# Start-up reordering: parameter loads moved to the sync queue, the first weight slab split in halves, and vector constants built after the first input remainders

A Trainium2 kernel in raw Bass, reviewed for correctness before it was run.

## The reference

~~~python
import math
import jax, jax.numpy as jnp
from jax import lax
import numpy as np
D_MODEL = 1024
BATCH = 1
SEQ = 512
DEPTH = 2
CHUNK = 64
HEAD_DIM = 64
A_HEADS = 8
A_KV_HEADS = 2
A_GROUP = A_HEADS // A_KV_HEADS
A_WINDOW = 128
A_WIN_CHUNKS = A_WINDOW // CHUNK
A_Q = A_HEADS * HEAD_DIM
A_KV = A_KV_HEADS * HEAD_DIM
B_HEADS = 8
B_HEAD_SIZE = 64
B_DIM = B_HEADS * B_HEAD_SIZE
R_DECAY = 64
R_ICLR = 64
R_VRES = 32
R_GATE = 128
B_GN_EPS = 64e-5
B_IN = 3 * B_DIM + R_DECAY + R_ICLR + R_GATE
EVEN_IN = A_Q + 2 * A_KV + B_IN
EVEN_OUT = A_Q + B_DIM
C_HEADS = 8
C_QK_DIM = 64
C_V_DIM = 2 * C_QK_DIM
C_DIM = C_HEADS * C_V_DIM
C_QK_COLS = C_HEADS * 2 * C_QK_DIM
ODD_IN = 2 * C_QK_COLS + C_DIM
SUBLN_EPS = 1e-5
Q_BLOCK = 128
D_FF = 2816
CONV_W = 3
LN_EPS = 1e-5
DEEPNORM_ALPHA = (2.0 * DEPTH) ** 0.25
DEEPNORM_BETA = (8.0 * DEPTH) ** -0.25
N_EVEN = (DEPTH + 1) // 2
N_ODD = DEPTH // 2
NEG_INF = -1e30
kernel_name = 'hybrid_swa_rwkv7_diffattn_encoder'
def alibi_slopes(n_heads):
    return jnp.exp2(-8.0 * jnp.arange(1, n_heads + 1, dtype=jnp.float32) / n_heads)
def layer_norm(x, g, b):
    xf = x.astype(jnp.float32)
    mu = jnp.mean(xf, -1, keepdims=True)
    var = jnp.mean(jnp.square(xf - mu), -1, keepdims=True)
    y = (xf - mu) * lax.rsqrt(var + LN_EPS) * g.astype(jnp.float32) + b.astype(jnp.float32)
    return y.astype(x.dtype)
def token_shift(h):
    return jnp.pad(h[:, :-1], ((0, 0), (1, 0), (0, 0)))
def sliding_window_sink_attention(q, k, v, sinks):
    f32 = jnp.float32
    b, t = q.shape[:2]
    nc = t // CHUNK
    pad = (A_WIN_CHUNKS - 1) * CHUNK
    span = A_WIN_CHUNKS * CHUNK
    qc = q.astype(f32).reshape(b, nc, CHUNK, A_KV_HEADS, A_GROUP, HEAD_DIM)
    kc = jnp.pad(k.astype(f32), ((0, 0), (pad, 0), (0, 0), (0, 0))).reshape(
        b, nc + A_WIN_CHUNKS - 1, CHUNK, A_KV_HEADS, HEAD_DIM)
    vc = jnp.pad(v.astype(f32), ((0, 0), (pad, 0), (0, 0), (0, 0))).reshape(
        b, nc + A_WIN_CHUNKS - 1, CHUNK, A_KV_HEADS, HEAD_DIM)
    kb = jnp.concatenate([kc[:, w:w + nc] for w in range(A_WIN_CHUNKS)], axis=2)
    vb = jnp.concatenate([vc[:, w:w + nc] for w in range(A_WIN_CHUNKS)], axis=2)
    s = jnp.einsum('bcqkgd,bcskd->bckgqs', qc, kb) * (HEAD_DIM ** -0.5)
    dist = jnp.abs(jnp.arange(CHUNK)[:, None] + pad - jnp.arange(span)[None, :]).astype(f32)
    slopes = alibi_slopes(A_HEADS).reshape(A_KV_HEADS, A_GROUP)
    s = s - slopes[:, :, None, None] * dist
    key_pos = jnp.arange(nc)[:, None] * CHUNK - pad + jnp.arange(span)[None, :]
    s = jnp.where((key_pos >= 0)[None, :, None, None, None, :], s, NEG_INF)
    sink = sinks.astype(f32).reshape(A_KV_HEADS, A_GROUP)[None, None, :, :, None, None]
    m = jnp.maximum(jnp.max(s, -1, keepdims=True), sink)
    p = jnp.exp(s - m)
    p = p / (jnp.sum(p, -1, keepdims=True) + jnp.exp(sink - m))
    o = jnp.einsum('bckgqs,bcskd->bcqkgd', p, vb)
    return o.reshape(b, t, A_Q)
def rwkv7_scan(r, w, k, v, a, bb):
    b, t, h, n = r.shape
    def step(S, inp):
        r_t, w_t, k_t, v_t, a_t, b_t = inp
        sa = jnp.einsum('bhij,bhj->bhi', S, a_t)
        S = S * w_t[:, :, None, :] + sa[..., None] * b_t[:, :, None, :] + v_t[..., None] * k_t[:, :, None, :]
        return S, jnp.einsum('bhij,bhj->bhi', S, r_t)
    xs = tuple(jnp.moveaxis(z, 1, 0) for z in (r, w, k, v, a, bb))
    _, y = lax.scan(step, jnp.zeros((b, h, n, n), jnp.float32), xs)
    return jnp.moveaxis(y, 0, 1)
def rwkv7_time_mix(hb, mu, w0, w2, a0, a2, g2, k_k, k_a, r_k, gn_g, gn_b, v_first, vres):
    f32 = jnp.float32
    b, t, _ = hb.shape
    hs = (hb + (token_shift(hb) - hb) * mu).astype(f32)
    cuts = [B_DIM, 2 * B_DIM, 3 * B_DIM, 3 * B_DIM + R_DECAY, 3 * B_DIM + R_DECAY + R_ICLR]
    r, k, v, w_lo, a_lo, g_lo = jnp.split(hs, cuts, axis=-1)
    w = -jax.nn.softplus(-(w0.astype(f32) + jnp.tanh(w_lo) @ w2.astype(f32))) - 0.5
    decay = jnp.exp(-jnp.exp(w))
    a = jax.nn.sigmoid(a0.astype(f32) + a_lo @ a2.astype(f32))
    g = jax.nn.sigmoid(g_lo) @ g2.astype(f32)
    if vres is None:
        v_first = v
    else:
        v0, v1, v2 = vres
        v = v + (v_first - v) * jax.nn.sigmoid(v0.astype(f32) + (v @ v1.astype(f32)) @ v2.astype(f32))
    def heads(z):
        return z.reshape(b, t, B_HEADS, B_HEAD_SIZE)
    kk = heads(k * k_k.astype(f32))
    kk = kk / jnp.maximum(jnp.sqrt(jnp.sum(jnp.square(kk), -1, keepdims=True)), 1e-12)
    k = k * (1.0 + (a - 1.0) * k_a.astype(f32))
    rh, kh, vh = heads(r), heads(k), heads(v)
    y = rwkv7_scan(rh, heads(decay), kh, vh, -kk, kk * heads(a))
    mean = jnp.mean(y, -1, keepdims=True)
    var = jnp.mean(jnp.square(y - mean), -1, keepdims=True)
    y = ((y - mean) * lax.rsqrt(var + B_GN_EPS)).reshape(b, t, B_DIM) * gn_g.astype(f32) + gn_b.astype(f32)
    bonus = jnp.sum(rh * kh * r_k.astype(f32), -1, keepdims=True) * vh
    y = y + bonus.reshape(b, t, B_DIM)
    return y * g, v_first
def differential_attention(h, lam, subln_g, lam_init):
    f32 = jnp.float32
    b, t, _ = h.shape
    q = h[..., :C_QK_COLS].astype(f32).reshape(b, t, C_HEADS, 2, C_QK_DIM) * (C_QK_DIM ** -0.5)
    k = h[..., C_QK_COLS:2 * C_QK_COLS].astype(f32).reshape(b, t, C_HEADS, 2, C_QK_DIM)
    v = h[..., 2 * C_QK_COLS:].astype(f32).reshape(b, t, C_HEADS, C_V_DIM)
    lam = lam.astype(f32)
    lam_full = jnp.exp(jnp.sum(lam[0] * lam[1])) - jnp.exp(jnp.sum(lam[2] * lam[3])) + lam_init
    slopes = alibi_slopes(C_HEADS)[:, None, None, None]
    kpos = jnp.arange(t)
    nqb = t // Q_BLOCK
    q_blocks = jnp.moveaxis(q.reshape(b, nqb, Q_BLOCK, C_HEADS, 2, C_QK_DIM), 1, 0)
    starts = jnp.arange(nqb) * Q_BLOCK
    def one_block(args):
        qb, start = args
        qpos = start + jnp.arange(Q_BLOCK)
        s = jnp.einsum('bqhmd,bshmd->bhmqs', qb, k)
        s = s - slopes * jnp.abs(qpos[:, None] - kpos[None, :]).astype(f32)
        visible = (kpos[None, :] // CHUNK) <= (qpos[:, None] // CHUNK)
        p = jax.nn.softmax(jnp.where(visible, s, NEG_INF), axis=-1)
        attn = p[:, :, 0] - lam_full * p[:, :, 1]
        return jnp.einsum('bhqs,bshd->bqhd', attn, v)
    o = lax.map(one_block, (q_blocks, starts))
    o = jnp.moveaxis(o, 0, 1).reshape(b, t, C_HEADS, C_V_DIM)
    o = o * lax.rsqrt(jnp.mean(jnp.square(o), -1, keepdims=True) + SUBLN_EPS) * subln_g.astype(f32)
    return (o * (1.0 - lam_init)).reshape(b, t, C_DIM)
def conv_gated_mlp(x, w_up, conv_w, conv_b, w_down):
    h = x @ w_up
    h = lax.conv_general_dilated(h, conv_w[:, None, :], window_strides=(1,),
                                 padding=[(CONV_W - 1, 0)],
                                 dimension_numbers=('NWC', 'WIO', 'NWC'),
                                 feature_group_count=2 * D_FF) + conv_b
    u, gate = h[..., :D_FF], h[..., D_FF:]
    return (jax.nn.silu(gate) * u) @ w_down
def setup_inputs(seed: int = 0) -> dict:
    key = jax.random.key(seed)
    keys = jax.random.split(key, 32)
    count = [0]
    def nxt():
        sub = keys[count[0]]
        count[0] += 1
        return sub
    def nrm(shape, scale):
        return scale * jax.random.normal(nxt(), shape, jnp.float32)
    def unif(shape, lo, hi):
        return jax.random.uniform(nxt(), shape, jnp.float32, lo, hi)
    NV = N_EVEN - 1
    return {
        'x': nrm((BATCH, SEQ, D_MODEL), 1.0),
        'ln_g': 1.0 + nrm((DEPTH, 2, D_MODEL), 0.05),
        'ln_b': nrm((DEPTH, 2, D_MODEL), 0.02),
        'ev_w_in': nrm((N_EVEN, D_MODEL, EVEN_IN), D_MODEL ** -0.5),
        'ev_sinks': nrm((N_EVEN, A_HEADS), 1.0),
        'ev_mu': unif((N_EVEN, B_IN), 0.0, 1.0),
        'ev_w0': unif((N_EVEN, B_DIM), -5.0, 0.5),
        'ev_w2': nrm((N_EVEN, R_DECAY, B_DIM), 0.5 * R_DECAY ** -0.5),
        'ev_a0': nrm((N_EVEN, B_DIM), 0.1),
        'ev_a2': nrm((N_EVEN, R_ICLR, B_DIM), 0.5 * R_ICLR ** -0.5),
        'ev_g2': nrm((N_EVEN, R_GATE, B_DIM), R_GATE ** -0.5),
        'ev_k_k': 0.85 + nrm((N_EVEN, B_DIM), 0.05),
        'ev_k_a': 1.0 + nrm((N_EVEN, B_DIM), 0.05),
        'ev_r_k': nrm((N_EVEN, B_HEADS, B_HEAD_SIZE), 0.1),
        'ev_gn_g': 1.0 + nrm((N_EVEN, B_DIM), 0.05),
        'ev_gn_b': nrm((N_EVEN, B_DIM), 0.02),
        'ev_v0': nrm((NV, B_DIM), 0.1),
        'ev_v1': nrm((NV, B_DIM, R_VRES), B_DIM ** -0.5),
        'ev_v2': nrm((NV, R_VRES, B_DIM), 0.5 * R_VRES ** -0.5),
        'ev_w_out': nrm((N_EVEN, EVEN_OUT, D_MODEL), DEEPNORM_BETA * EVEN_OUT ** -0.5),
        'od_w_in': nrm((N_ODD, D_MODEL, ODD_IN), D_MODEL ** -0.5),
        'od_lam': nrm((N_ODD, 4, C_QK_DIM), 0.1),
        'od_subln_g': 1.0 + nrm((N_ODD, C_V_DIM), 0.05),
        'od_w_out': nrm((N_ODD, C_DIM, D_MODEL), DEEPNORM_BETA * C_DIM ** -0.5),
        'ffn_w_up': nrm((DEPTH, D_MODEL, 2 * D_FF), D_MODEL ** -0.5),
        'ffn_conv_w': nrm((DEPTH, CONV_W, 2 * D_FF), CONV_W ** -0.5),
        'ffn_conv_b': nrm((DEPTH, 2 * D_FF), 0.02),
        'ffn_w_down': nrm((DEPTH, D_FF, D_MODEL), DEEPNORM_BETA * D_FF ** -0.5),
    }
def reference(x, ln_g, ln_b, ev_w_in, ev_sinks, ev_mu, ev_w0, ev_w2, ev_a0, ev_a2, ev_g2,
              ev_k_k, ev_k_a, ev_r_k, ev_gn_g, ev_gn_b, ev_v0, ev_v1, ev_v2, ev_w_out,
              od_w_in, od_lam, od_subln_g, od_w_out,
              ffn_w_up, ffn_conv_w, ffn_conv_b, ffn_w_down):
    b, t, _ = x.shape
    v_first = None
    for i in range(DEPTH):
        if i % 2 == 0:
            e = i // 2
            h = x @ ev_w_in[e]
            qa = h[..., :A_Q].reshape(b, t, A_HEADS, HEAD_DIM)
            ka = h[..., A_Q:A_Q + A_KV].reshape(b, t, A_KV_HEADS, HEAD_DIM)
            va = h[..., A_Q + A_KV:A_Q + 2 * A_KV].reshape(b, t, A_KV_HEADS, HEAD_DIM)
            ya = sliding_window_sink_attention(qa, ka, va, ev_sinks[e])
            vres = None if e == 0 else (ev_v0[e - 1], ev_v1[e - 1], ev_v2[e - 1])
            yb, v_first = rwkv7_time_mix(h[..., A_Q + 2 * A_KV:], ev_mu[e], ev_w0[e], ev_w2[e],
                                         ev_a0[e], ev_a2[e], ev_g2[e], ev_k_k[e], ev_k_a[e],
                                         ev_r_k[e], ev_gn_g[e], ev_gn_b[e], v_first, vres)
            y = jnp.concatenate([ya, yb], axis=-1).astype(x.dtype) @ ev_w_out[e]
        else:
            o = i // 2
            lam_init = 0.8 - 0.6 * math.exp(-0.3 * i)
            yc = differential_attention(x @ od_w_in[o], od_lam[o], od_subln_g[o], lam_init)
            y = yc.astype(x.dtype) @ od_w_out[o]
        x = layer_norm(DEEPNORM_ALPHA * x + y, ln_g[i, 0], ln_b[i, 0])
        f = conv_gated_mlp(x, ffn_w_up[i], ffn_conv_w[i], ffn_conv_b[i], ffn_w_down[i])
        x = layer_norm(DEEPNORM_ALPHA * x + f, ln_g[i, 1], ln_b[i, 1])
    return x
_drawn_inputs = setup_inputs
def setup_inputs(seed=0):
    import zlib
    import numpy as np
    out = dict(_drawn_inputs(seed))
    spreads = {}
    factors = {'ev_sinks': 8.0,
     'ev_w2': 8.0,
     'ev_a0': 8.0,
     'ev_k_k': 8.0,
     'ev_k_a': 7.37,
     'ev_gn_g': 7.724,
     'ev_gn_b': 8.0,
     'od_subln_g': 5.847,
     'ffn_conv_b': 6.491}
    for name, (base, spread) in spreads.items():
        noise = np.random.default_rng([zlib.crc32(name.encode()), seed]).standard_normal(out[name].shape)
        drawn = base * np.exp(spread * noise) if base else spread * noise
        out[name] = __import__('jax').numpy.asarray(drawn.astype(out[name].dtype))
    for name, factor in factors.items():
        out[name] = (out[name] * factor).astype(out[name].dtype)
    return out
~~~

## The kernel before

This version passed the check below.

Parts that the change does not touch are left out, as marked.

~~~python
import math
from contextlib import ExitStack
import concourse.bass as bass
from concourse import mybir
ALU = mybir.AluOpType
ACT = mybir.ActivationFunctionType
F32 = mybir.dt.float32
F32R = mybir.dt.float32r
I32 = mybir.dt.int32
U8 = mybir.dt.uint8
AX_X = mybir.AxisListType.X
P = 128
SEQ = 512
NT = SEQ // P
D = 1024
KT = D // P
DEPTH = 2
HD = 64
HEADS = 8
A_Q = HEADS * HD
A_KV = 2 * HD
B_DIM = HEADS * HD
B_TILES = B_DIM // P
B0 = A_Q + 2 * A_KV
EVEN_IN = B0 + 3 * B_DIM + 256
MU_TILES = (EVEN_IN - B0) // P
C_QK = 1024
F = 2816
FT = F // P
ALPHA = (2.0 * DEPTH) ** 0.25
LN_EPS = 1e-5
GN_EPS = 64e-5
SUBLN_EPS = 1e-5
LAM_INIT = 0.8 - 0.6 * math.exp(-0.3)
MASKED = 1e30
DECAY_SCALE = -math.exp(-0.5)
SLOPES = [2.0 ** (-8.0 * (h + 1) / HEADS) for h in range(HEADS)]
SLAB = 2048
COLS = SLAB // KT
ROWS = SLAB // D
# ... lines 41 to 48 left out
W_END = W_DN1 + FT // ROWS
# ... lines 50 to 52 left out
N_CHAN = 30
N_CONV = 4 * 2 * FT
CONV_HALF = N_CONV // 2
LEVELS = 6
RW_PE = ["A0", "A1", "AV", "T0"] + [s + str(k) for k in range(1, LEVELS) for s in ("P", "D", "T")] + ["P6", "D6", "HG", "R", "Y"]
RW_DVE = ["A0", "A1"] + [f"D{k}" for k in range(1, LEVELS + 1)] + ["R", "Y"]
RW_ACT = ["AV", "T0"] + [s + str(k) for k in range(1, LEVELS) for s in ("P", "T")] + ["P6", "HG", "R"]
TOK_GROUPS = 4 * NT
GN_AFTER = (("D1", 0), ("D2", 1), ("D3", 2))
# ... lines 62 to 86 left out
def encoder(nc, x, ln_g, ln_b, ev_w_in, ev_sinks, ev_mu, ev_w0, ev_w2, ev_a0, ev_a2, ev_g2, ev_k_k, ev_k_a,
            ev_r_k, ev_gn_g, ev_gn_b, ev_w_out, od_w_in, od_lam, od_subln_g, od_w_out,
            ffn_w_up, ffn_conv_w, ffn_conv_b, ffn_w_down, out):
    with ExitStack() as ctx:
        def sb(name, shape, dt=F32, where=ctx):
            return where.enter_context(nc.sbuf_tensor(name, shape, dt))
        def sem(name):
            return ctx.enter_context(nc.semaphore(name))
        bank_pair = [ctx.enter_context(nc.psum_tensor(f"bank_pair{i}", [P, 2, 512], F32)) for i in range(4)]
# ... lines 96 to 123 left out
        A_TOK, B_TOK, K_TOK, V_TOK = range(4)
        with ExitStack() as m0:
            rw = sb("rw", [P, 4, B_TILES, SEQ], F32, m0)
            RA, RR, RB, RK = range(4)
# ... lines 128 to 196 left out
        rms = small[:, 28:32]
        neg_mean = small[:, 32:36]
        shift = small[:, 36:40]
        mv = small[:, 56:64].rearrange("p (n s) -> p n s", n=4)
        rstd = small[:, 64:68]
        gn_m = small[:, 68:76]
        gn_v = small[:, 76:84]
        cn = small[:, 84:100].rearrange("p (j n) -> p j n", j=4)
        zsc = small[:, 100:112].rearrange("p (j n) -> p j n", j=4)
        bonus = small[:, 112:144].rearrange("p (n h) -> p n h", n=4)
        lam_s = small[:, 144:148]
        maxes = small[:, 148:150]
        bn2 = sb("bn2", [P, 2, 2, 6])
        par_rows = sem("par_rows")
        par_gn = sem("par_gn")
        x_in = [sem(f"x_in{n}") for n in range(NT)]
        w_landed = [sem(f"w_landed{i}") for i in range(2)]
        hi_done = sem("hi_done")
        lo_done = sem("lo_done")
        half_slab = sem("half_slab")
        consts_pool = sem("consts_pool")
        consts_dve = sem("consts_dve")
        par_ps = sem("par_ps")
        xt_ps = sem("xt_ps")
        xt_h = sem("xt_h")
        xt_l = sem("xt_l")
        mixed = sem("mixed")
        tile0_free = sem("tile0_free")
        squashed = sem("squashed")
        va_ps = sem("va_ps")
        va_out = sem("va_out")
        a_s = sem("a_s"); a_bias = sem("a_bias"); a_max = sem("a_max"); a_exp = sem("a_exp"); a_den = sem("a_den")
        a_t = sem("a_t"); a_tout = sem("a_tout"); a_v = sem("a_v"); a_y = sem("a_y")
        c_s = sem("c_s"); c_max = sem("c_max"); c_exp = sem("c_exp"); c_p = sem("c_p")
        c_t = sem("c_t"); c_tout = sem("c_tout"); c_v = sem("c_v"); c_yout = sem("c_yout"); c_y = sem("c_y")
        c_slopes = sem("c_slopes"); c_sq = sem("c_sq"); c_rms = sem("c_rms")
        lora = sem("lora")
# ... lines 234 to 266 left out
        dve_at = sem("dve_at")
        act_at = sem("act_at")
        pool_at = sem("pool_at")
        stored = sem("stored")
        MIX_COUNT = 14
        A_ITEMS, C_ITEMS = 16, 32
        A_BANKS, C_BANKS = transposed_banks(A_ITEMS, TOK_GROUPS), transposed_banks(C_ITEMS)
        def slot(n):
            return n % 2
        def w_cols(t, n):
            return t[:, slot(n), :].rearrange("p (k c) -> p k c", k=KT)
        def w_pair(t, n):
            return t[:, slot(n), :].rearrange("p (u k c) -> p u k c", u=2, k=KT)
        def w_rows(t, n):
            return t[:, slot(n), :].rearrange("p (r c) -> p r c", r=ROWS)
        block = ctx.enter_context(nc.Block())
        @block.sync
        def _(sp):
            def load(n, first, dst, src, at=0):
                sp.dma_start(dst, src).then_inc(w_landed[slot(first)], 16)
            def raw_free(n, late=True):
                if late:
                    sp.wait_ge(lo_done, n - 1)
            in0 = ev_w_in[0].rearrange("(k p) c -> p k c", p=P)
            for s, c0 in enumerate(IN0_COLS):
                raw_free(s, s >= 2)
                for h in range(2):
                    sp.dma_start(w_cols(w_raw, s)[:, 4 * h:4 * h + 4, :], in0[:, 4 * h:4 * h + 4, c0:c0 + COLS]) \
                        .then_inc(w_landed[slot(s)], 16)
            def rows_slab(base, w, n0, i, s):
                n = base + n0 + s
                sp.wait_ge(lo_done, n - 1 + 2 * i)
                for r in range(ROWS):
                    sp.dma_start(w_rows(w_raw, n)[:, r, :], w[bass.ds((2 * i + n0 + s) * ROWS * P + r * P, P), :]) \
                        .then_inc(w_landed[slot(n)], 16)
            def out_rows(base, w):
                for s in range(KT // ROWS):
                    rows_slab(base, w, s, 0, 0)
            def up(base, w):
                wv = w.rearrange("(k p) c -> p k c", p=P)
                with sp.Fori(0, FT // 2) as i:
                    for s in range(2):
                        sp.wait_ge(lo_done, base + s - 1 + 2 * i)
                        for u in range(2):
                            sp.dma_start(w_pair(w_raw, base + s)[:, u], wv[:, :, bass.ds(i * 2 * P + s * P + u * F, P)]) \
                                .then_inc(w_landed[slot(base + s)], 16)
            def down(base, w):
                with sp.Fori(0, (FT // ROWS) // 2) as i:
                    for s in range(2):
                        rows_slab(base, w, 0, i, s)
                rows_slab(base, w, FT // ROWS - 1, 0, 0)
            out_rows(W_OUT0, ev_w_out[0])
            up(W_UP0, ffn_w_up[0])
            down(W_DN0, ffn_w_down[0])
            in1 = od_w_in[0].rearrange("(k p) c -> p k c", p=P)
            with sp.Fori(0, (W_OUT1 - W_IN1) // 2) as i:
                for s in range(2):
                    sp.wait_ge(lo_done, W_IN1 + s - 1 + 2 * i)
                    for h in range(2):
                        sp.dma_start(w_cols(w_raw, W_IN1 + s)[:, 4 * h:4 * h + 4, :],
                                     in1[:, 4 * h:4 * h + 4, bass.ds(i * 2 * COLS + s * COLS, COLS)]) \
                            .then_inc(w_landed[slot(W_IN1 + s)], 16)
            out_rows(W_OUT1, od_w_out[0])
            up(W_UP1, ffn_w_up[1])
            down(W_DN1, ffn_w_down[1])
            for n in range(NT):
                sp.wait_ge(ln_x, 3 * NT + n + 1)
                if n == NT - 1:
                    sp.wait_ge(ln_last, DEPTH * 2)
                sp.dma_start(out[0, n * P:(n + 1) * P, :], x_tok[:, n, :]).then_inc(stored, 16)
            sp.wait_ge(stored, 16 * NT)
        @block.gpsimd
        def _(pool):
            at = [0]
            def link(ins):
                at[0] += 1
                ins.then_inc(pool_at, 1)
                pool.wait_ge(pool_at, at[0])
            def split(n, i=0):
                pool.wait_ge(hi_done, n + 1 + 2 * i)
                pool.tensor_tensor(w_lo[:, slot(n), :], w_raw[:, slot(n), :], w_hi[:, slot(n), :].bitcast(F32),
                                   ALU.subtract).then_inc(lo_done, 1)
            def norm_round(l):
                gb = (ln_gb0, ln_gbf, ln_gb1, ln_gbf)[l]
                for stage, n in staggered((("scale", 0), ("add", 1))):
# ... lines 352 to 356 left out
                    else:
                        if n == 0:
                            pool.wait_ge(gb_in[l], 32)
                        pool.wait_ge(ln_mul, l * (NT + 1) + n + 1)
                        cols = slice(0, D if n < NT - 1 else D // 2)
                        pool.tensor_tensor(x_tok[:, n, cols], x_tok[:, n, cols], gb[:, 1, cols], ALU.add).then_inc(ln_x, 1)
            pool.memset(ident[:], 0.0).then_inc(pool_at, 1)
            pool.memset(headsel[:], 1.0).then_inc(pool_at, 1)
            pool.memset(headsel_t[:], 1.0).then_inc(pool_at, 1)
            pool.memset(pairsel[:], 0.0).then_inc(pool_at, 1)
            at[0] = 4
            pool.wait_ge(pool_at, 4)
            pool.affine_select(out=ident[:], in_=ident[:], compare_op=ALU.not_equal, fill=1.0, base=0,
                               pattern=[[-1, P]], channel_multiplier=1).then_inc(consts_pool, 1)
            pool.iota(iota_i[:, 0, :], [[-1, 4 * P]], base=3 * P, channel_multiplier=1).then_inc(consts_pool, 1)
            pool.iota(iota_i[:, 1, 0:P], [[1, P]], base=0, channel_multiplier=-1).then_inc(consts_pool, 1)
            pool.iota(iota_i[:, 2, 0:P], [[1, P]], base=0, channel_multiplier=0).then_inc(consts_pool, 1)
            pool.iota(iota_i[:, 3, 0:P], [[0, P]], base=0, channel_multiplier=1).then_inc(consts_pool, 1)
            link(pool.affine_select(out=headsel[:], in_=headsel[:], compare_op=ALU.is_ge, fill=0.0, base=0,
                                    pattern=[[P, B_TILES], [-HD, HEADS]], channel_multiplier=1))
            pool.affine_select(out=headsel[:], in_=headsel[:], compare_op=ALU.is_ge, fill=0.0, base=HD - 1,
                               pattern=[[-P, B_TILES], [HD, HEADS]], channel_multiplier=-1).then_inc(consts_pool, 1)
            link(pool.affine_select(out=headsel_t[:], in_=headsel_t[:], compare_op=ALU.is_ge, fill=0.0, base=0,
                                    pattern=[[P, B_TILES], [1, P]], channel_multiplier=-HD))
            pool.affine_select(out=headsel_t[:], in_=headsel_t[:], compare_op=ALU.is_ge, fill=0.0, base=HD - 1,
                               pattern=[[-P, B_TILES], [-1, P]], channel_multiplier=HD).then_inc(consts_pool, 1)
            pool.memset(pairsel[0:HD, 0:1], 1.0).then_inc(consts_pool, 1)
            pool.memset(pairsel[HD:P, 1:2], 1.0).then_inc(consts_pool, 1)
            pool.wait_ge(consts_pool, 9)
            pool.memset(half_neg[:], -0.5).then_inc(consts_pool, 1)
            pool.memset(ones_row[:], 1.0).then_inc(consts_pool, 1)
            pool.memset(zbd[:], 0.0).then_inc(consts_pool, 1)
            pool.memset(mbd[:], 0.0).then_inc(consts_pool, 1)
            for n in range(W_UP0):
                split(n)
                if n == W_OUT0 + 1:
                    pool.wait_ge(a_tout, len(A_BANKS))
                    for h in range(2):
                        pool.memset(mt[:, h], 0.0).then_inc(rw_init, 1)
                    for c in range(NT):
                        pool.wait_ge(gn_dve, 4 * c + 1)
                        pool.tensor_tensor(tok[:, A_TOK, c, :], y_tok[:], y_tok[:], ALU.mult).then_inc(gn_pool, 1)
                        pool.wait_ge(gn_dve, 4 * c + 2)
                        pool.tensor_tensor(gn_v, gn_v, half_neg[:], ALU.pow).then_inc(gn_pool, 1)
                        pool.wait_ge(gn_dve, 4 * c + 3)
                        if c == 0:
                            pool.wait_ge(par_gn, 32)
                        link(pool.tensor_tensor(y_tok[:], y_tok[:], gn_gb[:, 0, :], ALU.mult))
                        link(pool.tensor_tensor(y_tok[:], y_tok[:], gn_gb[:, 1, :], ALU.add))
                        pool.wait_ge(gn_dve, 4 * c + 4)
                        pool.tensor_tensor(y_tok[:], y_tok[:], tok[:, V_TOK, c, :], ALU.add).then_inc(gn_pool, 1)
            split(W_UP0)
            norm_round(0)
            split(W_UP0 + 1)
            with pool.Fori(0, (W_IN1 + 1 - W_UP0 - 2) // 2) as i:
                split(W_UP0 + 2, i)
                split(W_UP0 + 3, i)
            norm_round(1)
            split(W_IN1 + 1)
# ... lines 416 to 433 left out
        def _(act):
            at = [0]
            def link(ins):
                at[0] += 1
                ins.then_inc(act_at, 1)
                act.wait_ge(act_at, at[0])
            def split(n, i=0, first=False):
                act.wait_ge(w_landed[slot(n)], 32 * (n // 2 + 1) + 32 * i)
                if not first:
                    act.wait_ge(half_slab, 2 * (n - 1) + 4 * i)
                act.activation(w_hi[:, slot(n), :], w_raw[:, slot(n), :], ACT.Copy).then_inc(hi_done, 1)
            def x_high(r, n):
                if True:
                    for h in range(2):
                        act.wait_ge(xt_ps, 8 * r + 2 * n + h + 1)
                        act.activation(xt_hi[:, 4 * h:4 * h + 4, n * P:(n + 1) * P],
                                       bank[2 * n + h].rearrange("p (k t) -> p k t", k=4), ACT.Copy).then_inc(xt_h, 1)
            def norm(l):
                for stage, n in staggered((("normalise", 0), ("high", 2))):
                    if stage == "normalise":
                        act.wait_ge(ln_rstd, l * NT + n + 1)
                        for cols in column_parts(n):
                            act.activation(x_tok[:, n, cols], x_tok[:, n, cols], ACT.Identity, bias=shift[:, n:n + 1],
                                           scale=rstd[:, n:n + 1]).then_inc(ln_norm, 1)
                    elif stage == "high" and l < 3:
                        x_high(l + 1, n)
            def load_gb(l, gb):
                act.dma_start(gb[:, 0, :], ln_g[l // 2, l % 2, :].partition_broadcast(P)).then_inc(gb_in[l], 16)
                act.dma_start(gb[:, 1, :], ln_b[l // 2, l % 2, :].partition_broadcast(P)).then_inc(gb_in[l], 16)
            def attention(items, banks, tiles, s_max, s_exp, s_t, s_tout, scores, probs, negs, dens, pt, sink, target, scale, others=0):
                for now in attention_steps(items, others):
                    for kind, i in now:
# ... lines 466 to 475 left out
                        elif kind in "TYO":
                            use = banks[(kind, i)]
                            act.wait_ge(s_t, use + 1)
                            if kind == "T":
                                nb = tiles(i) // P * (2 if sink else 1)
                                act.activation(pt[:, i % 2, 0:nb * P], bank[4 + use % 2][:, 0:nb * P], ACT.Copy) \
                                    .then_inc(s_tout, 1)
                            elif kind == "O":
                                act.activation(tok[:, i // NT, i % NT, :], bank[4 + use % 2], ACT.Copy).then_inc(s_tout, 1)
                            else:
                                src = bank[4 + use % 2][:].rearrange("p (c t) -> p c t", c=4)
                                if scale is None:
                                    act.activation(target(i), src, ACT.Copy).then_inc(s_tout, 1)
                                else:
                                    act.activation(target(i), src, ACT.Copy, scale=scale).then_inc(s_tout, 1)
            act.nop().then_inc(tile1_a, 4)
            for n in range(NT):
                act.dma_start(x_tok[:, n, :], x[0, n * P:(n + 1) * P, :]).then_inc(x_in[n], 16)
            rows = [(0, R_MU, ev_mu[0].rearrange("(t p) -> t p", p=P)),
                    (0, R_A0, ev_a0[0].rearrange("(t p) -> t p", p=P)),
                    (0, R_KK, ev_k_k[0].rearrange("(t p) -> t p", p=P)),
                    (0, R_KA, ev_k_a[0].rearrange("(t p) -> t p", p=P)),
                    (0, R_RK, ev_r_k[0].rearrange("(t e) d -> t (e d)", e=2)),
                    (0, N_CHAN, od_subln_g)]
            for k, r0, src in rows:
                act.dma_start(prow[r0:r0 + src.shape[0], k, :], src).then_inc(par_rows, 16)
            n_rows = len(rows)
            for l in range(DEPTH):
                src = ffn_conv_w[l].rearrange("w (t p) -> (w t) p", p=P)
                act.dma_start(prow[0:CONV_HALF, 1 + 2 * l, :], src[0:CONV_HALF]).then_inc(par_rows, 16)
                act.dma_start(prow[0:3 * 2 * FT - CONV_HALF, 2 + 2 * l, :], src[CONV_HALF:3 * 2 * FT]).then_inc(par_rows, 16)
                act.dma_start(prow[3 * 2 * FT - CONV_HALF:CONV_HALF, 2 + 2 * l, :],
                              ffn_conv_b[l].rearrange("(t p) -> t p", p=P)).then_inc(par_rows, 16)
                n_rows += 3
            act.dma_start(w2a2[0:HD, :], ev_w2[0]).then_inc(par_rows, 16)
            act.dma_start(w2a2[HD:P, :], ev_a2[0]).then_inc(par_rows, 16)
            act.dma_start(g2[:], ev_g2[0]).then_inc(par_rows, 16)
            act.dma_start(w0_row[:], ev_w0).then_inc(par_rows, 16)
            act.dma_start(sinks[:], ev_sinks[0].partition_broadcast(P)).then_inc(par_rows, 16)
            act.dma_start(lam_in[:], od_lam[0].partition_broadcast(P)).then_inc(par_rows, 16)
            n_rows += 6
            assert n_rows == N_PARAM_DMAS
            act.dma_start(gn_gb[:, 0, :], ev_gn_g[0].partition_broadcast(P)).then_inc(par_gn, 16)
            act.dma_start(gn_gb[:, 1, :], ev_gn_b[0].partition_broadcast(P)).then_inc(par_gn, 16)
            for n in range(NT):
                x_high(0, n)
                if n == 1:
                    split(0, first=True)
            split(1, first=True)
            act.wait_ge(consts_dve, 2)
            act.activation(lam_s[:, 2:4], lam_s[:, 0:2], ACT.Exp).then_inc(squashed, 1)
            def mix_target(t):
                if t == 0:
                    return wa[:]
                if t == 1:
                    return gate_in[:]
                j, which = (t - 2) % 4, (t - 2) // 4
                return (rw[:, RK, j, :], rw[:, RR, j, :], yt0[:, 4 + j, :])[which]
            def mix_row(t):
                return 12 + t if t < 2 else (4 + t - 2, t - 6, 8 + t - 10)[(t - 2) // 4]
            act.wait_ge(consts_dve, 3)
            for s in range(W_OUT0):
                for c in range(2):
                    t = 2 * s + c
                    if t < MIX_COUNT:
                        act.wait_ge(half_slab, t + 1)
                        r = mix_row(t)
                        act.activation(mix_target(t), bank[t % 4][:], ACT.Copy, scale=one_minus[:, r:r + 1]).then_inc(mixed, 1)
                split(s + 2)
                if s == 0:
# ... lines 546 to 570 left out
            def rw_step(n, step, h):
# ... lines 572 to 580 left out
                else:
                    dst = nst[:, 2 * h:2 * h + 2, :]
                    src = bank[4 * h + 3][:, 2 * P:3 * P].rearrange("p (a c) -> p a c", a=2)
                act.activation(dst, src, ACT.Copy).then_inc(rw_act[h], 1)
                if step == "R" and n < NT - 1:
                    t_from_identity(h)
            def t_from_identity(h):
                act.activation(tt[:, h], ident[:].unsqueeze(1).to_broadcast([P, 4, P]), ACT.Copy).then_inc(tt_ident[h], 1)
            def gn_transposed(n):
                act.wait_ge(gn_ps, n + 1)
                act.activation(yt0[:, 4:8, n * P:(n + 1) * P], bank[3][:].rearrange("p (c t) -> p c t", c=4), ACT.Copy) \
                    .then_inc(gn_out, 1)
            act.wait_ge(a_tout, len(A_BANKS))
            for h in range(2):
                t_from_identity(h)
# ... lines 596 to 635 left out
            with act.Fori(0, 2) as i:
                for s in range(2):
                    for c in range(2):
                        act.wait_ge(half_slab, 2 * W_IN1 + 8 + 2 * s + c + 1 + 4 * i)
                        act.activation(kc[:, bass.ds(4 * i + 2 * s + c, 1), :].rearrange("p o t -> p (o t)"),
                                       bank[2 * s + c][:], ACT.Copy).then_inc(tile1_a, 1)
                    split(W_IN1 + 6 + s, i)
            with act.Fori(0, 2) as i:
# ... lines 644 to 657 left out
        def _(pe):
# ... lines 659 to 662 left out
            def x_transposed(r):
                for n in range(NT):
                    if r == 0:
                        pe.wait_ge(x_in[n], 16)
                    else:
                        pe.wait_ge(ln_x, (r - 1) * NT + n + 1)
# ... lines 669 to 675 left out
            def first_slab(n, r, width, columns):
                hi, lo = columns(w_hi, n), columns(w_lo, n)
                pe.wait_ge(lo_done, n + 1)
                for t in range(2):
                    pe.wait_ge(xt_l, 8 * r + 4 * (t + 1))
# ... lines 681 to 691 left out
            def column_tile(n, c, psum):
# ... lines 693 to 696 left out
                ins.then_inc(half_slab, 1)
            def row_tiles(n, i, hi, lo, first, last, f0, after_mix=None):
                pe.wait_ge(lo_done, n + 1 + 2 * i)
                turns = (2, 3, 0, 1) if after_mix else range(NT)
                order = [(r, t) for t in turns for r in range(ROWS)] if last or after_mix else \
# ... lines 702 to 761 left out
            first_slab(0, 0, lambda c: pe.wait_ge(tile0_free, c + 1), w_cols)
            pe.wait_ge(par_rows, 16 * N_PARAM_DMAS)
            pe.transpose(bank[6][:, 0:N_CHAN + 1], prow[0:N_CHAN + 1, 0, :], ident[0:N_CHAN + 1, 0:N_CHAN + 1])
            for q in range(4):
# ... lines 766 to 768 left out
            def preparation(s):
# ... lines 770 to 801 left out
                elif s == 8:
# ... lines 803 to 808 left out
                    ins.then_inc(bon_ps, 1)
            pe.wait_ge(lo_done, 2)
            for c in range(2):
                pe.wait_ge(tile0_free, 3 + c)
                column_tile(1, c, bank[2 + c])
            for s in range(2, W_OUT0):
                pe.wait_ge(lo_done, s + 1)
                for c in range(2):
                    t = 2 * s + c
# ... lines 818 to 844 left out
            attention(A_ITEMS, A_BANKS, lambda i: 1 if i < 4 else 2, a_s, a_bias, 2, None, a_exp, a_t, a_tout, a_v, a_y, a_y,
                      a_score, a_probs, a_value, lambda g: ya[:, g % 2, :], lambda i, m: bank[(i % 2) * 2 + m],
                      TOK_GROUPS)
            pe.wait_ge(a_tout, len(A_BANKS))
            def rw_step(n, step, h):
                q = bank[4 * h:4 * h + 4]
# ... lines 851 to 929 left out
            for j in range(B_TILES):
                pe.matmul(bank[4 + j][:], g2[:, j * P:(j + 1) * P], gate_in[:], start=True, stop=True).then_inc(gate_ps, 1)
            gn_transposes(NT - 1)
            pe.wait_ge(gated, B_TILES)
            out_projection(W_OUT0, yt_hi0, yt_lo0, 0)
            x_transposed(1)
            def mlp(base, layer, f0):
                first_slab(base, 2 * layer + 1, lambda u: pe.wait_ge(conv_d, layer * 5 * FT + 3 + u), w_pair)
                def up_tiles(s, i):
                    if True:
                        pe.wait_ge(lo_done, base + s + 1 + 2 * i)
                        hi, lo = w_pair(w_hi, base + s), w_pair(w_lo, base + s)
                        for u in range(2):
# ... lines 943 to 960 left out
            first_slab(W_IN1, 2, lambda c: pe.wait_ge(tile1_d, c + 1), w_cols)
            pe.wait_ge(lo_done, W_IN1 + 2)
            for c in range(2):
                pe.wait_ge(tile1_d, 3 + c)
                column_tile(W_IN1 + 1, c, bank[2 + c])
            for part in range(2):
                with pe.Fori(1 - part, 2) as i:
                    for s in range(2):
                        pe.wait_ge(lo_done, W_IN1 + 4 * part + s + 1 + 2 * i)
                        for c in range(2):
                            t = 2 * s + c
# ... lines 972 to 979 left out
            with pe.Fori(0, 2) as i:
                for s in range(2):
                    n = W_IN1 + 8 + s
                    pe.wait_ge(lo_done, n + 1 + 2 * i)
                    pe.wait_ge(tile1_d, 10 + 2 * s + 4 * i)
                    hi, lo = w_cols(w_hi, n), w_cols(w_lo, n)
# ... lines 986 to 1000 left out
            attention(C_ITEMS, C_BANKS, lambda i: i // 8 + 1, c_s, c_exp, 1,
# ... lines 1002 to 1006 left out
                      lambda g: yc[:, g % 2, :], lambda i, m: bank[(i % 2) * 2 + m])
            pe.wait_ge(c_tout, len(C_BANKS))
            out_projection(W_OUT1, yt_hi1, yt_lo1, KT + FT)
            x_transposed(3)
            mlp(W_UP1, 1, 2 * KT + FT)
        @block.vector
        def _(dve):
            at = [0]
            def link(ins):
                at[0] += 1
                ins.then_inc(dve_at, 1)
                dve.wait_ge(dve_at, at[0])
            def x_low(r, n):
                if True:
                    for h in range(2):
                        dve.wait_ge(xt_h, 8 * r + 2 * n + h + 1)
                        view = (slice(None), slice(4 * h, 4 * h + 4), slice(n * P, (n + 1) * P))
                        dve.tensor_tensor(xt_lo[view], bank[2 * n + h].rearrange("p (k t) -> p k t", k=4),
                                          xt_hi[view].bitcast(F32), ALU.subtract).then_inc(xt_l, 1)
            def norm(l):
                gb = (ln_gb0, ln_gbf, ln_gb1, ln_gbf)[l]
                for stage, n in staggered((("statistics", 0), ("gain", 1), ("low", 3))):
                    if stage == "statistics":
                        if n < NT - 1:
                            dve.wait_ge(acc_tile, (NT - 1) * l + n + 1)
                        else:
                            dve.wait_ge(half_slab, 2 * (W_UP0, W_IN1, W_UP1, W_END)[l])
                        halves = [x_tok[:, n, h * 512:(h + 1) * 512] for h in range(2)]
                        for h, xs in enumerate(halves):
                            dve.scalar_tensor_tensor(out=xs, in0=xs, scalar=ALPHA, in1=bank[2 * n + h][:],
                                                     op0=ALU.mult, op1=ALU.add).then_inc(dve_at, 1)
                        for h, xs in enumerate(halves):
                            at[0] += 1
                            dve.wait_ge(dve_at, at[0])
                            ins = dve.bn_stats(bn2[:, n % 2, h, :], xs)
                            if h == 0:
# ... lines 1043 to 1048 left out
                    elif stage == "gain":
                        if n == 0:
                            dve.wait_ge(gb_in[l], 32)
                        for part, cols in enumerate(column_parts(n)):
                            done = l * (NT + 1) + n + part + 1
                            dve.wait_ge(ln_norm, done)
                            dve.tensor_tensor(x_tok[:, n, cols], x_tok[:, n, cols], gb[:, 0, cols], ALU.mult).then_inc(ln_mul, 1)
                            if part == 1:
                                dve.wait_ge(ln_mul, done)
                                dve.tensor_tensor(x_tok[:, n, cols], x_tok[:, n, cols], gb[:, 1, cols], ALU.add) \
                                    .then_inc(ln_last, 1)
                    elif l < 3:
                        x_low(l + 1, n)
            def row_tile(src, hi, lo, f, i, s, used):
                if used is not None:
                    dve.wait_ge(half_slab, used)
                dve.tensor_copy(hi[:, s, :], src).then_inc(act_split_h, 1)
                dve.wait_ge(act_split_h, f + 1 + 2 * i)
                dve.tensor_tensor(lo[:, s, :], src, hi[:, s, :].bitcast(F32), ALU.subtract).then_inc(act_split, 1)
            def attention(items, scores, dist, s_s, s_bias, s_max, s_exp, prev, sink, slope, s_v, finish_item, finish_group,
                          others=0):
                for now in attention_steps(items, others):
                    for kind, i in now:
                        if kind == "S":
# ... lines 1073 to 1085 left out
                            if sink:
                                j = i % 4
                                link(dve.tensor_tensor(maxes, maxes, sinks[:, 2 * j:2 * j + 2], ALU.max))
                            ins = dve.tensor_scalar(neg_max[:, i % 2, :], maxes, -1.0, None, ALU.mult)
                            if sink:
                                link(ins)
                                ins = dve.tensor_tensor(sink_e[:, i % 2, :], sinks[:, 2 * j:2 * j + 2], neg_max[:, i % 2, :],
                                                        ALU.add)
                            ins.then_inc(s_max, 1)
                        elif kind == "C":
                            dve.wait_ge(s_exp, i + 1)
                            finish_item(i)
                        elif kind == "G":
                            dve.wait_ge(s_v, 4 * i + 4)
                            finish_group(i)
            dve.nop().then_inc(tile0_free, 4)
            dve.nop().then_inc(conv_d, 10)
            dve.nop().then_inc(tile1_d, 4)
            dve.wait_ge(consts_pool, 5)
            link(dve.tensor_copy(dist_f[:], iota_i[:, 0, :]))
            link(dve.scalar_tensor_tensor(out=dist_f[:], in0=dist_f[:], scalar=-1.0, in1=dist_f[:], op0=ALU.mult, op1=ALU.max))
            link(dve.tensor_copy(dist_a[:], dist_f[:, 2 * P:4 * P]))
            link(dve.memset(dist_f[0:HD, 4 * P - HD:4 * P], MASKED))
            link(dve.tensor_copy(dist_c[:], dist_f[:]))
            dve.memset(dist_a[0:HD, 0:HD], MASKED)
            dve.memset(dist_a[0:HD, 2 * P - HD:2 * P], MASKED)
            link(dve.memset(dist_a[HD:P, 0:P], MASKED))
            diff = iota_i[:, 1, 0:P]
            for q in range(4):
                link(dve.tensor_scalar(tri4[:, q, :], diff, 0.0, None, ALU.is_gt if q % 2 == 0 else ALU.is_ge))
            link(dve.tensor_scalar(ucum[:], diff, 0.0, DECAY_SCALE, ALU.is_ge, ALU.mult))
            link(dve.tensor_tensor(mask_t[:, 0, :], iota_i[:, 2, 0:P], iota_i[:, 3, 0:P], ALU.bitwise_xor))
            for k in range(LEVELS + 1):
                link(dve.tensor_scalar(mask_t[:, 1, :], mask_t[:, 0, :], k, None, ALU.logical_shift_right))
                link(dve.scalar_tensor_tensor(out=merge[:, k, :], in0=mask_t[:, 1, :], scalar=1.0, in1=tri4[:, 0, :],
                                              op0=ALU.is_equal, op1=ALU.mult))
            for n in range(NT):
                x_low(0, n)
            dve.wait_ge(par_ps, 1)
            link(dve.tensor_copy(chan[:], bank[6][:, 0:N_CHAN]))
            link(dve.tensor_scalar(one_minus[:], chan[:], -1.0, 1.0, ALU.mult, ALU.add))
            link(dve.tensor_scalar(sub_g[:], bank[6][:, N_CHAN:N_CHAN + 1], 1.0 - LAM_INIT, None, ALU.mult))
            dve.tensor_copy(conv[:].rearrange("p l c -> p (l c)"), bank[7][:, 0:DEPTH * N_CONV]).then_inc(consts_dve, 1)
            lam = lam_in[:].rearrange("p (a b) d -> p a b d", b=2)
            link(dve.tensor_tensor(lam_in[:, 0:4:2, :], lam[:, :, 0, :], lam[:, :, 1, :], ALU.mult))
            dve.tensor_reduce(lam_s[:, 0:2], lam_in[:, 0:4:2, :], AX_X, ALU.add).then_inc(consts_dve, 1)
            dve.wait_ge(squashed, 1)
            link(dve.memset(lam_c[:, 0:1], 1.0))
            dve.scalar_tensor_tensor(out=lam_c[:, 1:2], in0=lam_s[:, 3:4], scalar=-LAM_INIT, in1=lam_s[:, 2:3],
                                     op0=ALU.add, op1=ALU.subtract).then_inc(consts_dve, 1)
            def mix_target(t):
                if t == 0:
                    return wa[:]
                if t == 1:
                    return gate_in[:]
                j, which = (t - 2) % 4, (t - 2) // 4
# ... lines 1142 to 1150 left out
            def key_squares():
                for j in range(B_TILES):
                    dve.wait_ge(tile0_free, 4 + 2 + j + 1)
                    link(dve.tensor_scalar(rw[:, RA, j, :], rw[:, RK, j, :], chan[:, R_KK + j:R_KK + j + 1], None, ALU.mult))
                    dve.tensor_tensor(sq[:, j, :], rw[:, RA, j, :], rw[:, RA, j, :], ALU.mult).then_inc(kk_sq, 1)
            def centre_decays():
                for j in range(B_TILES):
# ... lines 1158 to 1162 left out
                    dve.tensor_tensor(epos[:, j, :, 1:P + 1], ls, cn[:, j, :].unsqueeze(2).to_broadcast([P, NT, P]),
                                      ALU.subtract).then_inc(centred, 1)
                dve.tensor_tensor(zsc, cn[:, :, 0:NT - 1], cn[:, :, 1:NT], ALU.add).then_inc(centred, 1)
            def scaled(j):
                c = lambda r: (chan[:, r + j:r + j + 1])
                A, K, KK, R = rw[:, RB, j, :], rw[:, RK, j, :], rw[:, RA, j, :], rw[:, RR, j, :]
# ... lines 1169 to 1387 left out
            attention(C_ITEMS, c_scores, None, c_s, None, c_max, c_exp, None, False, None, c_v,
                      c_item, c_group)
            dve.wait_ge(c_tout, len(C_BANKS))
            out_projection(W_OUT1, yt1, yt_hi1, yt_lo1, KT + FT)
            norm(2)
            mlp(W_UP1, 1, 2 * KT + FT)
            norm(3)
N_PARAM_DMAS = 18
_INS = ['x', 'ln_g', 'ln_b', 'ev_w_in', 'ev_sinks', 'ev_mu', 'ev_w0', 'ev_w2', 'ev_a0', 'ev_a2', 'ev_g2', 'ev_k_k', 'ev_k_a',
        'ev_r_k', 'ev_gn_g', 'ev_gn_b', 'ev_w_out', 'od_w_in', 'od_lam', 'od_subln_g', 'od_w_out',
        'ffn_w_up', 'ffn_conv_w', 'ffn_conv_b', 'ffn_w_down']
_OUTS = [((1, SEQ, D), 'float32')]
def kernel(**inputs):
# ... lines 1401 to 1406 left out
    for name in _INS:
        a = _np.ascontiguousarray(inputs[name])
        arrays[f"in_{name}_dram"] = a
        args.append(nc.dram_tensor(f"in_{name}_dram", a.shape, _mybir.dt.from_np(a.dtype), kind="ExternalInput").ap())
    for i, (shape, dtype) in enumerate(_OUTS):
        dt = _mybir.dt.from_np(_np.dtype(dtype))
        args.append(nc.dram_tensor(f"out_{i}_dram", shape, dt, kind="ExternalOutput").ap())
# ... lines 1414 to 1417 left out
~~~

## The change

The change shortens the path to the first matmul. The small parameter loads leave the scalar engine's queue and go out from the sync queue after weight slabs 0 and 1, and slab 1 waits until input tile 2 has landed. Slab 0 is rounded and subtracted in two halves, so the Pool engine can start on the first half while the scalar engine handles the next input tile. The vector engine computes the first input remainders before it builds the triangular masks, the cumulative-sum matrix and the merge masks.

~~~diff
--- before.py
+++ after.py
@@ -211,8 +211,9 @@
         par_gn = sem("par_gn")
         x_in = [sem(f"x_in{n}") for n in range(NT)]
         w_landed = [sem(f"w_landed{i}") for i in range(2)]
         hi_done = sem("hi_done")
+        first_half_hi = sem("first_half_hi")
         lo_done = sem("lo_done")
         half_slab = sem("half_slab")
         consts_pool = sem("consts_pool")
         consts_dve = sem("consts_dve")
@@ -281,16 +282,43 @@
             return t[:, slot(n), :].rearrange("p (r c) -> p r c", r=ROWS)
         block = ctx.enter_context(nc.Block())
         @block.sync
         def _(sp):
-            def load(n, first, dst, src, at=0):
-                sp.dma_start(dst, src).then_inc(w_landed[slot(first)], 16)
-            def raw_free(n, late=True):
-                if late:
-                    sp.wait_ge(lo_done, n - 1)
+            def small_loads():
+                rows = [(0, R_MU, ev_mu[0].rearrange("(t p) -> t p", p=P)),
+                        (0, R_A0, ev_a0[0].rearrange("(t p) -> t p", p=P)),
+                        (0, R_KK, ev_k_k[0].rearrange("(t p) -> t p", p=P)),
+                        (0, R_KA, ev_k_a[0].rearrange("(t p) -> t p", p=P)),
+                        (0, R_RK, ev_r_k[0].rearrange("(t e) d -> t (e d)", e=2)),
+                        (0, N_CHAN, od_subln_g)]
+                for k, r0, src in rows:
+                    sp.dma_start(prow[r0:r0 + src.shape[0], k, :], src).then_inc(par_rows, 16)
+                n_rows = len(rows)
+                for l in range(DEPTH):
+                    src = ffn_conv_w[l].rearrange("w (t p) -> (w t) p", p=P)
+                    sp.dma_start(prow[0:CONV_HALF, 1 + 2 * l, :], src[0:CONV_HALF]).then_inc(par_rows, 16)
+                    sp.dma_start(prow[0:3 * 2 * FT - CONV_HALF, 2 + 2 * l, :], src[CONV_HALF:3 * 2 * FT]).then_inc(par_rows, 16)
+                    sp.dma_start(prow[3 * 2 * FT - CONV_HALF:CONV_HALF, 2 + 2 * l, :],
+                                  ffn_conv_b[l].rearrange("(t p) -> t p", p=P)).then_inc(par_rows, 16)
+                    n_rows += 3
+                sp.dma_start(w2a2[0:HD, :], ev_w2[0]).then_inc(par_rows, 16)
+                sp.dma_start(w2a2[HD:P, :], ev_a2[0]).then_inc(par_rows, 16)
+                sp.dma_start(g2[:], ev_g2[0]).then_inc(par_rows, 16)
+                sp.dma_start(w0_row[:], ev_w0).then_inc(par_rows, 16)
+                sp.dma_start(sinks[:], ev_sinks[0].partition_broadcast(P)).then_inc(par_rows, 16)
+                sp.dma_start(lam_in[:], od_lam[0].partition_broadcast(P)).then_inc(par_rows, 16)
+                n_rows += 6
+                assert n_rows == N_PARAM_DMAS
+                sp.dma_start(gn_gb[:, 0, :], ev_gn_g[0].partition_broadcast(P)).then_inc(par_gn, 16)
+                sp.dma_start(gn_gb[:, 1, :], ev_gn_b[0].partition_broadcast(P)).then_inc(par_gn, 16)
             in0 = ev_w_in[0].rearrange("(k p) c -> p k c", p=P)
             for s, c0 in enumerate(IN0_COLS):
-                raw_free(s, s >= 2)
+                if s == 1:
+                    sp.wait_ge(x_in[2], 16)
+                if s == 2:
+                    small_loads()
+                if s >= 2:
+                    sp.wait_ge(lo_done, s - 1)
                 for h in range(2):
                     sp.dma_start(w_cols(w_raw, s)[:, 4 * h:4 * h + 4, :], in0[:, 4 * h:4 * h + 4, c0:c0 + COLS]) \
                         .then_inc(w_landed[slot(s)], 16)
             def rows_slab(base, w, n0, i, s):
@@ -386,9 +414,16 @@
             pool.memset(half_neg[:], -0.5).then_inc(consts_pool, 1)
             pool.memset(ones_row[:], 1.0).then_inc(consts_pool, 1)
             pool.memset(zbd[:], 0.0).then_inc(consts_pool, 1)
             pool.memset(mbd[:], 0.0).then_inc(consts_pool, 1)
-            for n in range(W_UP0):
+            half = slice(0, SLAB // 2)
+            pool.wait_ge(first_half_hi, 1)
+            pool.tensor_tensor(w_lo[:, 0, half], w_raw[:, 0, half], w_hi[:, 0, half].bitcast(F32), ALU.subtract)
+            half = slice(SLAB // 2, SLAB)
+            pool.wait_ge(hi_done, 1)
+            pool.tensor_tensor(w_lo[:, 0, half], w_raw[:, 0, half], w_hi[:, 0, half].bitcast(F32), ALU.subtract) \
+                .then_inc(lo_done, 1)
+            for n in range(1, W_UP0):
                 split(n)
                 if n == W_OUT0 + 1:
                     pool.wait_ge(a_tout, len(A_BANKS))
                     for h in range(2):
@@ -490,38 +525,14 @@
                                     act.activation(target(i), src, ACT.Copy, scale=scale).then_inc(s_tout, 1)
             act.nop().then_inc(tile1_a, 4)
             for n in range(NT):
                 act.dma_start(x_tok[:, n, :], x[0, n * P:(n + 1) * P, :]).then_inc(x_in[n], 16)
-            rows = [(0, R_MU, ev_mu[0].rearrange("(t p) -> t p", p=P)),
-                    (0, R_A0, ev_a0[0].rearrange("(t p) -> t p", p=P)),
-                    (0, R_KK, ev_k_k[0].rearrange("(t p) -> t p", p=P)),
-                    (0, R_KA, ev_k_a[0].rearrange("(t p) -> t p", p=P)),
-                    (0, R_RK, ev_r_k[0].rearrange("(t e) d -> t (e d)", e=2)),
-                    (0, N_CHAN, od_subln_g)]
-            for k, r0, src in rows:
-                act.dma_start(prow[r0:r0 + src.shape[0], k, :], src).then_inc(par_rows, 16)
-            n_rows = len(rows)
-            for l in range(DEPTH):
-                src = ffn_conv_w[l].rearrange("w (t p) -> (w t) p", p=P)
-                act.dma_start(prow[0:CONV_HALF, 1 + 2 * l, :], src[0:CONV_HALF]).then_inc(par_rows, 16)
-                act.dma_start(prow[0:3 * 2 * FT - CONV_HALF, 2 + 2 * l, :], src[CONV_HALF:3 * 2 * FT]).then_inc(par_rows, 16)
-                act.dma_start(prow[3 * 2 * FT - CONV_HALF:CONV_HALF, 2 + 2 * l, :],
-                              ffn_conv_b[l].rearrange("(t p) -> t p", p=P)).then_inc(par_rows, 16)
-                n_rows += 3
-            act.dma_start(w2a2[0:HD, :], ev_w2[0]).then_inc(par_rows, 16)
-            act.dma_start(w2a2[HD:P, :], ev_a2[0]).then_inc(par_rows, 16)
-            act.dma_start(g2[:], ev_g2[0]).then_inc(par_rows, 16)
-            act.dma_start(w0_row[:], ev_w0).then_inc(par_rows, 16)
-            act.dma_start(sinks[:], ev_sinks[0].partition_broadcast(P)).then_inc(par_rows, 16)
-            act.dma_start(lam_in[:], od_lam[0].partition_broadcast(P)).then_inc(par_rows, 16)
-            n_rows += 6
-            assert n_rows == N_PARAM_DMAS
-            act.dma_start(gn_gb[:, 0, :], ev_gn_g[0].partition_broadcast(P)).then_inc(par_gn, 16)
-            act.dma_start(gn_gb[:, 1, :], ev_gn_b[0].partition_broadcast(P)).then_inc(par_gn, 16)
             for n in range(NT):
                 x_high(0, n)
-                if n == 1:
-                    split(0, first=True)
+                if n < 2:
+                    act.wait_ge(w_landed[0], 32)
+                    cols = slice(n * SLAB // 2, (n + 1) * SLAB // 2)
+                    act.activation(w_hi[:, 0, cols], w_raw[:, 0, cols], ACT.Copy).then_inc((first_half_hi, hi_done)[n], 1)
             split(1, first=True)
             act.wait_ge(consts_dve, 2)
             act.activation(lam_s[:, 2:4], lam_s[:, 0:2], ACT.Exp).then_inc(squashed, 1)
             def mix_target(t):
@@ -1109,8 +1120,10 @@
             link(dve.tensor_copy(dist_c[:], dist_f[:]))
             dve.memset(dist_a[0:HD, 0:HD], MASKED)
             dve.memset(dist_a[0:HD, 2 * P - HD:2 * P], MASKED)
             link(dve.memset(dist_a[HD:P, 0:P], MASKED))
+            for n in range(NT):
+                x_low(0, n)
             diff = iota_i[:, 1, 0:P]
             for q in range(4):
                 link(dve.tensor_scalar(tri4[:, q, :], diff, 0.0, None, ALU.is_gt if q % 2 == 0 else ALU.is_ge))
             link(dve.tensor_scalar(ucum[:], diff, 0.0, DECAY_SCALE, ALU.is_ge, ALU.mult))
@@ -1118,10 +1131,8 @@
             for k in range(LEVELS + 1):
                 link(dve.tensor_scalar(mask_t[:, 1, :], mask_t[:, 0, :], k, None, ALU.logical_shift_right))
                 link(dve.scalar_tensor_tensor(out=merge[:, k, :], in0=mask_t[:, 1, :], scalar=1.0, in1=tri4[:, 0, :],
                                               op0=ALU.is_equal, op1=ALU.mult))
-            for n in range(NT):
-                x_low(0, n)
             dve.wait_ge(par_ps, 1)
             link(dve.tensor_copy(chan[:], bank[6][:, 0:N_CHAN]))
             link(dve.tensor_scalar(one_minus[:], chan[:], -1.0, 1.0, ALU.mult, ALU.add))
             link(dve.tensor_scalar(sub_g[:], bank[6][:, N_CHAN:N_CHAN + 1], 1.0 - LAM_INIT, None, ALU.mult))
~~~

## The check

The check is the build for the chip, then a run in the instruction-level simulator with its race detector on. The run must end, and the outputs must be finite and agree with the reference within bounds. The ways it can end:

A. it passes
B. a data race: two accesses to the same memory (SBUF, PSUM or DRAM) that nothing orders, a PSUM bank conflict among them
C. a semaphore race: a wait that different increments can meet, or an increment or clear that is not ordered with a wait and can change what the wait sees
D. deadlock or hang: instructions wait on each other for ever, whether the build finds the cycle, the simulator stops, or the run times out
E. NaN or inf turns up in an output or on the way
F. wrong values: finite, but they differ from the reference by more than the check allows
G. a read of memory that was never written or still holds another tile's data, or an access out of bounds
H. the build refuses the kernel: no space, an operand or instruction that the hardware rules do not allow, or a check of the builder such as low-precision accumulation
I. the chip stops the program with an error

## The review, before the run

**Slab 0 counts.** ACT does `x_high(0, 0)`, the first half, `x_high(0, 1)`, then the second half. `(first_half_hi, hi_done)[n]` gives one increment to each semaphore. So `hi_done` is still 1 after slab 0, and `split(1)` on Pool still waits for 2. `lo_done` rises once, on the second half, so every later `lo_done` wait keeps its number. The slices are 0:1024 and 1024:2048 on both engines. They cover the slab and do not overlap, so Pool reading the first half of `w_hi` while ACT writes the second is safe.

**Landing of slab 0.** Both ACT halves wait for `w_landed[0]` at 32, which is both DMAs in full. The next increments on that semaphore come from slab 2. SP issues slab 2 only after `lo_done` reaches 1, which follows `hi_done` and so both ACT waits. No other increment can meet the wait.

**Least trusted place.** Pool's first-half `tensor_tensor` carries no increment. PE's read of `w_lo` and SP's overwrite of `w_raw` slot 0 both rely on `lo_done` from the second half. This holds only if a later Pool completion covers an earlier one. Each Q7 core finishes its share of one instruction before the next, and an instruction completes when all eight are done. The passing version already needs ordered Pool completions: DVE's `consts_pool` wait for 5 has further Pool increments behind it. DVE uses the same idiom: two `dist_a` memsets without increments precede a linked third. The second half does not read the first half's output, so the Trainium skill's GPSIMD page warning on cross-core reads does not apply.

**`w_hi` and `w_lo` reuse.** `split(2)` on ACT waits for `half_slab` at 2. PE reaches that after `lo_done` 1, so Pool's reads are finished too.

**Moved loads.** There are 6 + 2·3 + 6 = 18 increments of 16 on `par_rows`, matching `N_PARAM_DMAS`, and two on `par_gn`, matching Pool's 32. They had no preceding wait on ACT, so an alias with an early buffer would already have raced. SP issues them before its `lo_done` wait, so PE's `par_rows` wait after slab 0 cannot block them. The removed `load` has no caller, and `raw_free` had only the replaced one.

**Deadlock.** SP's wait on `x_in[2]` needs only ACT's opening DMAs. Slab 0 is issued before it, so ACT's `w_landed[0]` wait is met. DVE's early `x_low` needs `xt_h`, then `xt_ps`, then `x_in` and Pool's constants. The block it jumped over increments only `dve_at`, DVE's own counter, so no other engine's early progress depended on it. Pool finishes its constants before waiting on `first_half_hi`.

**Constants now after `x_low`.** `xt_l` no longer implies that `tri4`, `ucum` and `merge` are written, so a PE reader ordered only by `xt_l` would race. PE's `first_slab` reads weights and transposed x. The parameter transposes read `prow` and `ident`. The recurrence preparation uses mixed tiles; ACT mixes after `consts_dve` at 3, and DVE's mixing follows in its own program order. Those increments stand behind the constants. The preparation body is not shown, so this rests on its data dependence. `iota_i` is read a little later, but in that interval ACT writes only `xt_hi` and the weight buffers before its `consts_dve` waits.

**PSUM.** Each `x_low` still follows ACT's read of the same bank through `xt_h`. `first_slab` waits for `xt_l` at 4 and 8, so banks 6 and 7 are free before the parameter transposes. The `link` numbering is unchanged, since `x_low` increments `xt_l`.

**Build and numerics.** One more semaphore, the same tiles, and half-width slices of the same dtypes and bitcasts. The arithmetic is identical element by element.

Chances: A 88%, B 5%, C 2%, D 2%, E 0.5%, F 0.5%, G 0.5%, H 1%, I 0.5%.

Forecast: A

## The result

The version passed the check.

## Which parts matter

Each of these was run through the same check:

- the change without its part at lines 285 to 292 (from `def load(n, first, dst, src, at=0):`) of the kernel before: deadlocked ("DeadlockException: Deadlock detected! / simulate(): machine quiescent with 40 timeline(s) still parked — deadlock: /   core 0 I-1959: parked on DeviceAcquire { device: Engine { engine: PE, component: WAIT_STAGE }, role: OTHER, parts: DeviceParts { mask: 65535, mode: 0 } }")
- the change without its part at lines 390 to 390 (from `for n in range(W_UP0):`) of the kernel before: passed the check
- the change without its part at lines 494 to 523 (from `rows = [(0, R_MU, ev_mu[0].rearrange("(t p) -> t p", p=P)),`) of the kernel before: failed with a data race ("RaceCondition: Single-core race (core 0) / WRITE(prow) without proper synchronization with prior op WRITE(prow) that updates par_rows to 16, but this WRITE only waited on par_rows >= 0. Both are SDMA packets (numbered per (queue, engine) ring, over the whole run, in the order their producers registered them): prior is packets on HWDGE queue of Activation (qActDynamicHW) engines 0,1,2,3,4,5,6,7,8,9,10,11,12,13 (#4 on engine 0); current is packets on HWDGE queue of SP (qSPDynamicHW) engines 0,1,2,3,4,5,6,7,8,9,10,11,12,13 (#4 on engine 0): different DMA qu")

## Why

**The parameter loads: moved once, and both sides matter.** PE waits `pe.wait_ge(par_rows, 16 * N_PARAM_DMAS)`, which is 288. `small_loads` makes 6 + 2·3 + 6 = 18 increments of 16, so the count is exact. Two runs decide that the addition and the removal belong together.

- Without the SP part, the loads are issued nowhere. In code order PE's wait stands after `first_slab(0, ...)`. No holder stands behind it, because no instruction increments `par_rows`. DVE's `par_ps` wait and ACT's `consts_dve` waits depend on it in turn. The run ended as "machine quiescent with 40 timeline(s) still parked". The message names PE's wait stage but not the semaphore; the link to `par_rows` comes from the code.
- Without the ACT part, both queues load the same tiles. The tool reported `WRITE(prow) without proper synchronization with prior op WRITE(prow)`, one on `qActDynamicHW` and one on `qSPDynamicHW`. Neither engine's parameter loads wait for the other's. This run also restores ACT's undivided `split(0, first=True)`, so `first_half_hi` would get no increment and Pool would park. The race was reported first.

**Where the loads stand on SP.** They come at `s == 2`, before `sp.wait_ge(lo_done, s - 1)`. The position has a limit. `lo_done` 3 needs Pool's `split(2)`, which needs ACT's `split(2)`. That one follows `act.wait_ge(consts_dve, 3)`, which needs DVE's `par_ps` wait and so the parameters. Loads placed behind the `lo_done` wait of slab 4 would therefore close a cycle (not run).

**Slab 0 in halves.** `(first_half_hi, hi_done)[n]` gives `hi_done` one increment for the whole slab. Had both halves incremented `hi_done`, it would read 2 after slab 0. Pool's `split(1)` could then pass before ACT rounded slab 1 (not run). Both halves wait for `w_landed[0]` at 32. A wait at 16 could be met by a mixture of the two DMAs' increments (not run).

**The unsignalled Pool half.** Only the second subtraction increments `lo_done`, and PE and SP rely on it for both halves. The full version passed, so the checker accepts a later Pool completion as covering an earlier one. The run without the Pool part is the same case on ACT. There Pool waits only for `hi_done` 1, nobody waits on `first_half_hi`, and the run passed. That run also shows that the divided subtraction on Pool is not needed for correctness.

**DVE order.** `x_low` now runs before `tri4`, `ucum` and `merge` are built. Its wait on `xt_h` leads back to x, to Pool's constants and, from tile 1 on, to slab 0's landing, which ACT waits for after `x_high(0, 0)`; none of these needs the jumped-over block. `consts_dve` still follows those constants in program order, and mixing follows `consts_dve`. A consumer ordered only by `xt_l` would now race; the pass shows none. PSUM reuse still rests on `pe.wait_ge(xt_l, 8 * r + 4 * (t + 1))`.

**Not settled.** No run leaves out the DVE move or the `x_in[2]` wait alone. The code that reads the masks and the cumulative-sum matrix is not printed. Nothing shows whether the start became faster.

## On a chip

The reliance on the second Pool subtraction to cover the first fits the Trainium skill's GPSIMD page, where each core finishes its share of one instruction before the next and completion takes all eight cores; that it covers both halves on silicon is an inference from that page. Whether the new queue placement and the earlier `x_low` save time is shown by nothing here.

## The review in hindsight

The forecast was right. The deciding step was to count each moved or split increment. The review found 18 on `par_rows` and two on `par_gn`, and one each on `hi_done` and `lo_done` for slab 0. It then asked for every moved block whether another engine's progress needed it earlier.

It named the unsignalled Pool half as the place of least trust. It closed it with the order of work inside each Q7 core and with idioms already in the passing version: DVE's `consts_pool` wait for 5 and the unlinked `dist_a` memsets. The run without the Pool part supports the same kind of reasoning on ACT.

One argument was right but could have said more. For the moved loads, "SP issues them before its `lo_done` wait, so PE's `par_rows` wait after slab 0 cannot block them" is true but does not say which wait would be dangerous. Tracing `lo_done` 3 back to `consts_dve` 3 shows that the limit is slab 4's wait, not slab 2's. The review left a race open at hidden readers of the masks; it said openly that the preparation body is not shown.

## What to carry to other kernels

When loads move from one engine's queue to another, check that the old copies are gone and that the new ones make the same count: here a missing producer hung the run, and a doubled one was a race between two DMA queues. When a compute step is split, check that the old semaphore still rises by what its waits expect, and that an increment on the last piece alone covers the earlier pieces. For a split DMA it need not, even on one queue: by the Trainium skill's DMA page, completion is not FIFO per issuing engine, and the completion of a later DMA on fewer SDMA engines says nothing about an earlier one's other engines. When constants move behind other work, list their readers and find the semaphore that orders each one.
